# A change to a kernel

A Trainium2 kernel in Tile for eight cores. Each change is traced through the code before it is run; then its result is given, and at the end why.

## The inputs

From the reference program:

~~~python
D_MODEL = 2048
BATCH = 1
SEQ = 512
DEPTH = 1
GRID_W = 64
NA_HEADS = 16
NA_HEAD_DIM = 64
NA_WIDTH = NA_HEADS * NA_HEAD_DIM
NA_WIN_ROWS = 8
NA_WIN_COLS = 16
NA_QBLOCK_COLS = 16
NA_KBLOCK_COLS = NA_QBLOCK_COLS + NA_WIN_COLS
ML_HEADS = 4
ML_HEAD_DIM = 256
ML_WIDTH = ML_HEADS * ML_HEAD_DIM
ML_CHUNK = 128
CONV_WIDTH = 3
D_FF = 5504
LN_EPS = 1e-5
NEG_BIG = -1e30
DEEPNORM_ALPHA = (2 * DEPTH) ** 0.25
DEEPNORM_BETA = (8 * DEPTH) ** -0.25
IN_SIZES = (3 * NA_WIDTH, ML_WIDTH, ML_WIDTH, ML_WIDTH, ML_WIDTH, 4 * ML_HEADS, 2 * D_MODEL)
IN_WIDTH = sum(IN_SIZES)
IN_SPLIT_POINTS = tuple(int(v) for v in np.cumsum(IN_SIZES)[:-1])
kernel_name = "hybrid_natten_mlstm_convglu_deepnorm"
_drawn_inputs = setup_float32
def setup_float32(seed: int = 0) -> dict:
    key = jax.random.key(0)
    ks = jax.random.split(key, 20)
    f32 = jnp.float32
    nrm = lambda k, shape, sc: jax.random.normal(k, shape, f32) * sc
    L = DEPTH
    return {
        "x": nrm(ks[0], (BATCH, SEQ, D_MODEL), 1.0),
        "w_in": nrm(ks[1], (L, D_MODEL, IN_WIDTH), D_MODEL ** -0.5),
        "na_rpb": nrm(ks[2], (L, NA_HEADS, 2 * NA_WIN_ROWS - 1, 2 * NA_WIN_COLS - 1), 0.1),
        "ml_conv_w": nrm(ks[3], (L, CONV_WIDTH, 2 * ML_WIDTH), CONV_WIDTH ** -0.5),
        "ml_conv_b": nrm(ks[4], (L, 2 * ML_WIDTH), 0.02),
        "ml_igate_b": nrm(ks[5], (L, 2 * ML_HEADS), 0.1),
        "ml_fgate_b": jnp.linspace(3.0, 6.0, 2 * ML_HEADS, dtype=f32)[None, :] + nrm(ks[6], (L, 2 * ML_HEADS), 0.1),
        "ml_norm_w": 1.0 + nrm(ks[7], (L, ML_WIDTH), 0.1),
        "w_branch_na": nrm(ks[8], (L, NA_WIDTH, D_MODEL), NA_WIDTH ** -0.5),
        "w_branch_ml": nrm(ks[9], (L, ML_WIDTH, D_MODEL), ML_WIDTH ** -0.5),
        "w_out": nrm(ks[10], (L, D_MODEL, D_MODEL), D_MODEL ** -0.5 * DEEPNORM_BETA),
        "ln1_g": 1.0 + nrm(ks[11], (L, D_MODEL), 0.1),
        "ln1_b": nrm(ks[12], (L, D_MODEL), 0.02),
        "ffn_w_up": nrm(ks[13], (L, D_MODEL, 2 * D_FF), D_MODEL ** -0.5),
        "ffn_conv_w": nrm(ks[14], (L, CONV_WIDTH, D_FF), CONV_WIDTH ** -0.5),
        "ffn_conv_b": nrm(ks[15], (L, D_FF), 0.02),
        "ffn_w_down": nrm(ks[16], (L, D_FF, D_MODEL), D_FF ** -0.5 * DEEPNORM_BETA),
        "ln2_g": 1.0 + nrm(ks[17], (L, D_MODEL), 0.1),
        "ln2_b": nrm(ks[18], (L, D_MODEL), 0.02),
    }
def setup_float32(seed=0):
    import zlib
    import numpy as np
    out = dict(_drawn_inputs(seed))
    spreads = {}
    factors = {'na_rpb': 8.0,
     'ml_conv_b': 8.0,
     'ml_igate_b': 46.005,
     'ml_norm_w': 3.755,
     'ln1_b': 2.775,
     'ffn_conv_b': 8.0,
     'ln2_b': 2.856}
    for name, (base, spread) in spreads.items():
        noise = np.random.default_rng([zlib.crc32(name.encode()), seed]).standard_normal(out[name].shape)
        drawn = base * np.exp(spread * noise) if base else spread * noise
        out[name] = __import__('jax').numpy.asarray(drawn.astype(out[name].dtype))
    for name, factor in factors.items():
        out[name] = (out[name] * factor).astype(out[name].dtype)
    return out
def setup_inputs():
    return {k: jnp.asarray(v).astype(jnp.bfloat16) for k, v in setup_float32(0).items()}
~~~

## The kernel

This version passes the check below.

~~~python
import concourse.bass as bass
from concourse import mybir
from concourse.libnrt import PhysicalAddress
from concourse.kernels.custom_comms.operand import DstId, remote_transfer
from concourse.kernels.custom_comms.subchip_allgather import plan
BF = mybir.dt.bfloat16
F32 = mybir.dt.float32
A = mybir.ActivationFunctionType
OP = mybir.AluOpType
X = mybir.AxisListType.X
ds = bass.ds
GROUPS = [list(range(8))]
ALPHA = 2.0 ** 0.25
EPS = 1e-5
NEG = -1e30
def input_shard_spec():
    C = ("core_a", "core_b", "hbm")
    return {
        "x": (None, None, C),
        "na_rpb": (None, C, None, None),
        "w_branch_na": (None, None, C),
        "w_branch_ml": (None, None, C),
        "w_out": (None, C, None),
        "ffn_conv_w": (None, None, C),
        "ffn_conv_b": (None, C),
        "ffn_w_down": (None, C, None),
    }
def kernel(tc, ins, outs):
    nc = tc.nc
    V, S, G, T, SP = nc.vector, nc.scalar, nc.gpsimd, nc.tensor, nc.sync
    from contextlib import ExitStack
    ctx = ExitStack()
    with ctx:
        ET = mybir.EngineType
        ctx.enter_context(tc.manual_schedule(engines={ET.PE, ET.SP, ET.DVE, ET.Activation}))
        wp = ctx.enter_context(tc.sbuf_pool(name="wp", bufs=1))
        ps = ctx.enter_context(tc.psum_pool(name="ps", bufs=6))
        ptp = ctx.enter_context(tc.psum_pool(name="pt", bufs=2))
        dp = ctx.enter_context(tc.tile_pool(name="dr", bufs=1, space=bass.MemoryType.DRAM))
        def mm_tile(shape, dt=F32):
            return ps.tile(shape, dt, name="mm", tag="mm")
        def tp_tile(shape, dt=F32):
            return ptp.tile(shape, dt, name="tp", tag="tp")
        def after(later, earlier):
            tc.add_manual_dep(later.ins, earlier.ins.name,
                              mybir.DependencyInfo(mybir.DependencyClass.Sync, mybir.DependencyReason.DATA), reason="pace")
        sent = []
        def hold(nm):
            if sent:
                tc.hold_ready_signals(GROUPS, sent[-1], stream=nm)
        pair_plan = plan(2, 0)
        assert pair_plan == plan(2, 1)
        def pair_gather(dst, src, nm):
            with tc.collective(replica_groups=GROUPS, shared_outs=[dst[:]], sems=1, stream=nm) as cc:
                for arm in tc.SwitchCoreId([ET.Pool], n=128):
                    me = pair_plan[arm.pa.phys]
                    cc.remote_dma_fused([
                        remote_transfer(dst_ids=[DstId(rid=to.rid, pnc=to.pnc)], dma_engine_mask=w.engines,
                                        remote_sem=cc.sems[0].sem, src=src, dst=dst[:, me.rank])
                        for w in me.writes for to in [PhysicalAddress.from_phys(w.dst)]])
                cc.wait_inc(cc.sems[0], 16, acquire=[dst[:]])
        wz = wp.tile([128, 512], BF, name="wz")
        V.memset(wz[:].bitcast(F32), 0.0)
        wz2 = wp.tile([1, 2], BF, name="wz2")
        identf = wp.tile([128, 128], F32, name="identf")
        V.memset(identf[:], 0.0)
        G.affine_select(out=identf[:], in_=identf[:], pattern=[[-1, 128]], compare_op=OP.not_equal, fill=1.0, base=0, channel_multiplier=1)
        identb = wp.tile([128, 128], BF, name="identb")
        idc = V.tensor_copy(identb[:], identf[:])
        x_d = ins["x"][0]
        xa = wp.tile([128, 2, 1024], BF, name="xa", tag="bigA")
        xr = xa[:, 0].rearrange("p (c d) -> p c d", c=4)
        xs_ = xa[:, 1].rearrange("p (b t) -> p b t", b=2)
        xv = x_d.rearrange("(c p) d -> p c d", p=128)
        for h in range(2):
            S.dma_start(out=xr[:, 2 * h:2 * h + 2], in_=xv[:, 2 * h:2 * h + 2])
        rpb = wp.tile([1, 2, 2, 465], BF, name="rpb", tag="t12")
        S.dma_start(out=rpb[:, 0], in_=ins["na_rpb"][0].rearrange("h a b -> h (a b)").rearrange("(o h) n -> o h n", o=1))
        pid = SP.partition_id()
        win = ins["w_in"][0].rearrange("(k p) n -> p k n", p=128)
        w_qk = wp.tile([128, 16, 256], BF, name="w_qk", tag="w8")
        qkcol = 3072 + 256 * (pid // 2) + 1024 * (pid % 2)
        rows = wp.tile([34, 128], BF, name="rows")
        G.memset(rows[:], 0.0)
        chbase = 256 * (pid // 2) + 1024 * (pid % 2)
        wq_ld = []
        for b in range(2):
            for i in range(2):
                wq_ld.append(SP.dma_start(out=w_qk[:, b + 8 * i:8 * i + 8:2], in_=win[:, b + 8 * i:8 * i + 8:2, ds(qkcol, 256)]))
        gb16 = wp.tile([128, 16], BF, name="gb16")
        for i, nm in enumerate(("ml_igate_b", "ml_fgate_b")):
            v = ins[nm][0]
            SP.dma_start(out=gb16[:, 8 * i:8 * i + 8], in_=bass.AP(tensor=v.tensor, offset=v.offset, ap=[[0, 128], [1, 8]]))
        SP.dma_start(out=rows[0:6, :], in_=ins["ml_conv_w"][0].rearrange("i n -> i n")[:, ds(chbase, 256)].rearrange("i (j p) -> i j p", p=128))
        SP.dma_start(out=rows[6:8, :], in_=ins["ml_conv_b"][0:1, ds(chbase, 256)].rearrange("o (j p) -> (o j) p", p=128))
        w_vg = wp.tile([128, 16, 132], BF, name="w_vg", tag="w4")
        flying, gate = [], []
        def load(out, in_):
            ld = SP.dma_start(out=out, in_=in_)
            if gate:
                after(ld, gate.pop())
            if len(flying) >= 3:
                after(ld, flying[-3])
            flying.append(ld)
            return ld
        mhalf = wp.tile([128, 4], F32, name="mhalf")
        V.memset(mhalf[:], -0.5)
        vpid = V.partition_id()
        par = vpid % 2
        head = vpid // 2
        xT = wp.tile([128, 16, 512], BF, name="xT", tag="bigB")
        qk_ps = [mm_tile([128, 512]) for _ in range(2)]
        gb4 = wp.tile([128, 4], F32, name="gb4")
        def gate_cols():
            V.tensor_copy(w_vg[:, :, 128:132].rearrange("p k (a o) -> p k a o", o=1),
                          w_g16[:].rearrange("p k (a h) -> p k a h", h=4)[:, :, :, ds(head, 1)])
            V.tensor_copy(gb4[:].rearrange("p (a o) -> p a o", o=1),
                          gb16[:].rearrange("p (a h) -> p a h", h=4)[:, :, ds(head, 1)])
        wps = mm_tile([128, 512])
        def warm(n):
            for _ in range(n):
                T.matmul(wps[:], wz[:, 0:128], wz[:], start=True, stop=True)
        warm(3)
        ppid = T.partition_id()
        warm(4)
        def x_tr(h, b):
            pt = (tp_tile, mm_tile)[b]([128, 256], BF)
            for c in range(2):
                T.transpose(pt[:, c * 128:(c + 1) * 128], xr[:, 2 * h + c, b * 128:(b + 1) * 128], identb[:])
            return (V.tensor_copy, S.copy)[h](xs_[:, b, 256 * h:256 * h + 256], pt[:])
        x_tr(0, 0)
        x_tr(1, 0)
        warm(1)
        after(wq_ld[3], x_tr(0, 1))
        warm(4)
        for h in range(2):
            (V.tensor_copy, S.copy)[h](rpb[:, 1, h], rpb[:, 0, h, ::-1])
        xTv = xT[:].rearrange("p (r b) t -> p b r t", b=2)
        xorder = [(0, 0, 128), (0, 128, 256), (0, 256, 512), (1, 0, 256), (1, 256, 512)]
        def x_gather(pieces, nm):
            with tc.collective(replica_groups=GROUPS, shared_outs=[xTv[:, b, :, t0:t1] for b, t0, t1 in pieces], sems=len(pieces), stream=nm) as cc:
                incs = [cc.remote_dma_broadcast_einops(xTv[:, b, :, t0:t1], xs_[:, b, t0:t1], remote_sem=sem, repeat="R p f -> S p R f") for (b, t0, t1), sem in zip(pieces, cc.sems)]
                for (b, t0, t1), sem, inc in zip(pieces, cc.sems, incs):
                    cc.wait_inc(sem, inc, acquire=[xTv[:, b, :, t0:t1]])
                sent.append(cc.last_trigger.ins)
        def qk_mm(pieces):
            for b, t0, t1 in pieces:
                for k in range(b, 16, 2):
                    for j in range(2):
                        qm = T.matmul(qk_ps[j][:, t0:t1], w_qk[:, k, j * 128:(j + 1) * 128], xT[:, k, t0:t1], start=(k == 0 and t0 == 0), stop=(k == 15 and t1 == 512))
            return qm
        x_gather(xorder[:4], "xg")
        gate.append(qk_mm(xorder[:1]))
        x_tr(1, 1)
        x_gather(xorder[4:], "xh")
        xres = wp.tile([128, 4, 256], BF, name="xres")
        xg_trig = sent[-1]
        def pool_after(i, what=xg_trig):
            tc.add_manual_dep(i.ins, what.name, mybir.DependencyInfo(mybir.DependencyClass.NoSync, mybir.DependencyReason.DATA), reason="order on Pool")
        hold("xr")
        xres_f = xres[:].rearrange("p q f -> p (q f)")
        with tc.collective(replica_groups=GROUPS, shared_outs=[xres_f], sems=1, stream="xr") as cc:
            inc = cc.remote_dma_broadcast_einops(xres_f, xa[:, 0], remote_sem=cc.sems[0], rearrange="R (S a) d -> S (R a) d")
            cc.wait_inc(cc.sems[0], inc, acquire=[xres_f])
            sent.append(cc.last_trigger.ins)
        zp = wp.tile([1, 64], BF, name="zp")
        pool_after(G.memset(zp[:], 0.0))
        rpd = dp.tile([1, 992], BF, name="rpd")
        G.dma_start(out=rpd[:, 0:16], in_=zp[:, 0:16])
        G.dma_start(out=rpd[:, 946:992], in_=zp[:, 0:46])
        G.dma_start(out=rpd[:, 16:946], in_=rpb[:, 1].rearrange("o h n -> o (h n)"))
        m16 = wp.tile([16, 3, 32], BF, name="m16")
        pool_after(G.memset(m16[:], 0.0))
        for pat, a, b, step, base, cop in ((0, 0, 32, -1, 39, OP.is_ge), (0, 0, 16, 1, -23, OP.is_gt), (1, 0, 32, -1, 31, OP.is_ge),
                                           (1, 0, 32, 1, -15, OP.is_gt), (2, 16, 32, -1, 7, OP.is_ge), (2, 0, 32, 1, -7, OP.is_gt)):
            G.affine_select(out=m16[:, pat, a:b], in_=m16[:, pat, a:b], pattern=[[step, b - a]], compare_op=cop, fill=NEG, base=base, channel_multiplier=step)
        Tb = wp.tile([16, 3, 30, 32], BF, name="Tb", tag="t12")
        for pat in range(3):
            src = bass.AP(tensor=rpd[:].tensor, offset=rpd[:].offset + 8 * pat, ap=[[1, 16], [31, 30], [1, 32]])
            G.dma_start(out=Tb[:, pat], in_=src)
        onesb = wp.tile([128, 128], BF, name="onesb")
        V.memset(onesb[:], 1.0)
        tri = wp.tile([128, 2, 128], BF, name="tri")
        pool_after(G.affine_select(out=tri[:, 0], in_=onesb[:], pattern=[[1, 128]], compare_op=OP.is_ge, fill=0.0, base=0, channel_multiplier=-1))
        pool_after(G.affine_select(out=tri[:, 1], in_=onesb[:], pattern=[[-1, 128]], compare_op=OP.is_ge, fill=0.0, base=0, channel_multiplier=1))
        bigm = wp.tile([128, 2, 4, 512], BF, name="bigm", tag="br8")
        pool_after(G.memset(bigm[:].bitcast(F32), 0.0))
        G.affine_select(out=bigm[:, 0], in_=bigm[:, 0], pattern=[[-128, 4], [1, 512]], compare_op=OP.is_ge, fill=1e30, base=0, channel_multiplier=-1)
        G.affine_select(out=bigm[:, 1], in_=bigm[:, 1], pattern=[[128, 4], [-1, 512]], compare_op=OP.is_ge, fill=1e30, base=0, channel_multiplier=1)
        gpar = G.partition_id() % 2
        qk_mm(xorder[1:])
        w_g16 = wp.tile([128, 16, 16], BF, name="w_g16")
        load(w_g16[:], win[:, :, 7168:7184])
        for i in range(4):
            load(w_vg[:, 4 * i:4 * i + 4, 0:128], win[:, 4 * i:4 * i + 4, ds(5120 + pid * 128, 128)])
        w_na = wp.tile([128, 3, 16, 128], BF, name="w_na", tag="w12")
        w_o = wp.tile([128, 16, 256], BF, name="w_o", tag="wo8")
        def load_na(n):
            for i in range(2):
                load(w_na[:, n, 8 * i:8 * i + 8], win[:, 8 * i:8 * i + 8, ds(n * 1024 + pid * 128, 128)])
        def rows_ld(i):
            SP.dma_start(out=rows[8 + 6 * i:13 + 6 * i, :], in_=ins["ffn_conv_w"][0, i:i + 1, 0:640].rearrange("o (j p) -> (o j) p", p=128))
            SP.dma_start(out=rows[13 + 6 * i:14 + 6 * i, 0:48], in_=ins["ffn_conv_w"][0, i:i + 1, 640:688])
        load_na(1)
        for i in range(3):
            rows_ld(i)
        load_na(0)
        SP.dma_start(out=rows[26:31, :], in_=ins["ffn_conv_b"][0:1, 0:640].rearrange("o (j p) -> (o j) p", p=128))
        SP.dma_start(out=rows[31:32, 0:48], in_=ins["ffn_conv_b"][0:1, 640:688])
        SP.dma_start(out=rows[32:34, :], in_=ins["ml_norm_w"][0:1, ds(256 * (pid // 2), 256)].rearrange("o (j p) -> (o j) p", p=128))
        load_na(2)
        for i in range(2):
            load(w_o[:, 8 * i:8 * i + 8], win[:, 8 * i:8 * i + 8, ds(6144 + 256 * (pid // 2), 256)])
        gate_cols()
        cprm_ps = tp_tile([128, 8], BF)
        T.transpose(cprm_ps[:], rows[0:8, :], identb[0:8, 0:8])
        cprm = wp.tile([128, 8], F32, name="cprm")
        V.tensor_copy(cprm[:], cprm_ps[:])
        mx_ctx = ExitStack()
        mx = mx_ctx.enter_context(tc.sbuf_pool(name="mx", bufs=1))
        qk_s = mx.tile([128, 3, 512], BF, name="qk_s")
        v_s = qk_s[:, 2].rearrange("p (c d) -> p c d", d=128)
        tab = mx.tile([1, 1], F32, name="tab")
        cvs = mx.tile([128, 2, 512], F32, name="cvs", tag="c4", bufs=2)
        for j in range(2):
            S.activation(cvs[:, j], qk_ps[j][:], A.Identity, bias=cprm[:, 6 + j:7 + j], scale=cprm[:, 2 + j:3 + j])
        th_ = mx.tile([128, 2, 512], F32, name="th_", tag="c4", bufs=2)
        for j in range(2):
            V.scalar_tensor_tensor(cvs[:, j, 1:512], qk_ps[j][:, 0:511], cprm[:, 0 + j:1 + j], cvs[:, j, 1:512], OP.mult, OP.add)
            V.scalar_tensor_tensor(cvs[:, j, 0:511], qk_ps[j][:, 1:512], cprm[:, 4 + j:5 + j], cvs[:, j, 0:511], OP.mult, OP.add)
            S.activation(th_[:, j], cvs[:, j], A.Tanh, scale=0.5)
        for j in range(2):
            V.scalar_tensor_tensor(qk_s[:, j], th_[:, j], 1.0, cvs[:, j], OP.add, OP.mult)
        gt = mx.tile([128, 4, 4], F32, name="gt")
        pvs = [mm_tile([128, 132]) for _ in range(3)] + [tp_tile([128, 132])]
        for i in range(4):
            for c in range(4):
                for k in range(4 * i, 4 * i + 4):
                    T.matmul(pvs[c][:], xT[:, k, c * 128:(c + 1) * 128], w_vg[:, k], start=(k == 0), stop=(k == 15))
                if i == 3:
                    S.copy(v_s[:, c], pvs[c][:, 0:128])
                    gtl = V.tensor_tensor(gt[:, :, c], pvs[c][:, 128:132], gb4[:], OP.add)
        qkp = mx.tile([128, 2, 1536], BF, name="qkp")
        pair_gather(qkp, qk_s[:].rearrange("p j t -> p (j t)"), "qkv")
        for pat in range(3):
            tadd = G.tensor_tensor(Tb[:, pat], Tb[:, pat], m16[:, pat:pat + 1].broadcast_to([16, 30, 32]), OP.add)
            after(tadd, gtl)
            sent.append(tadd.ins)
        Td = dp.tile([16, 6, 480], BF, name="Td")
        td = G.dma_start(out=Td[:], in_=Tb[:].rearrange("q a (h d) k -> q (a h) (d k)", h=2))
        Ball = wp.tile([128, 6, 256], BF, name="Ball")
        SP.dma_start(out=Ball[:], in_=bass.AP(tensor=Td[:].tensor, offset=Td[:].offset, ap=[[32, 8], [2880, 16], [480, 6], [1, 256]]))
        w_mg = wp.tile([128, 2, 16, 256], BF, name="w_mg", tag="w16")
        for n in range(2):
            for i in range(2):
                load(w_mg[:, n, 8 * i:8 * i + 8], win[:, 8 * i:8 * i + 8, ds(7184 + 2048 * n + pid * 256, 256)])
        wup = ins["ffn_w_up"][0].rearrange("(k p) n -> p k n", p=128)
        w_up = wp.tile([128, 16, 2, 640], BF, name="w_up")
        def load_up(n, i):
            for h in (4 * i, 4 * i + 2):
                load(w_up[:, h:h + 2, n], wup[:, h:h + 2, ds(5504 * n + pid * 688, 640)])
        load_up(0, 0)
        w_rm = wp.tile([128, 16, 128], BF, name="w_rm", tag="w4")
        w_br = wp.tile([128, 2, 8, 256], BF, name="w_br", tag="br8")
        load(w_br[:, 0], ins["w_branch_na"][0].rearrange("(k p) n -> p k n", p=128))
        load(w_br[:, 1], ins["w_branch_ml"][0].rearrange("(k p) n -> p k n", p=128))
        w_db = wp.tile([128, 2, 2048], BF, name="w_db", tag="w8")
        wdn = ins["ffn_w_down"][0]
        az = mx.tile([128, 2, 4], F32, name="az")
        V.scalar_tensor_tensor(az[:], gt[:, 2:4], -1.0, gt[:, 2:4], OP.mult, OP.max)
        S.activation(az[:], az[:], A.Exp, scale=-1.0)
        S.activation(az[:], az[:], A.Ln, bias=1.0)
        S.activation(tab[:], onesb[0:1, 0:1], A.Exp)
        for n in range(2):
            V.memset(w_rm[:, :, 64 * n + 48:64 * n + 64].bitcast(F32), 0.0)
        lfcs = mx.tile([128, 2, 2, 4], F32, name="lfcs")
        lf, cs = lfcs[:, 0], lfcs[:, 1]
        V.scalar_tensor_tensor(lf, gt[:, 2:4], 0.0, az[:], OP.min, OP.subtract)
        V.memset(cs, 0.0)
        zer = mx.tile([128, 4], F32, name="zer")
        V.memset(zer[:], 0.0)
        V.tensor_tensor_scan(cs[:, 0, 1:4], lf[:, 0, 0:3], zer[:, 0:3], 0.0, OP.add, OP.add)
        V.tensor_tensor_scan(cs[:, 1, 0:3][:, ::-1], lf[:, 1, 1:4][:, ::-1], zer[:, 0:3], 0.0, OP.add, OP.add)
        def parts(src, shape, nm):
            out = mx.tile([128, 3] + shape, BF, name=nm)
            rest = mx.tile([128] + shape, F32, name=nm + "r")
            V.tensor_copy(out[:, 0], src)
            V.tensor_tensor(rest[:], src, out[:, 0], OP.subtract)
            V.tensor_copy(out[:, 1], rest[:])
            V.tensor_tensor(out[:, 2], rest[:], out[:, 1], OP.subtract)
            return out
        lc3 = parts(lfcs[:], [2, 2, 4], "lc3")
        kst = [0, 8, 24, 32]
        qn = mx.tile([128, 4, 8, 16], BF, name="qn")
        kn = mx.tile([128, 512], BF, name="kn")
        vn = mx.tile([128, 4, 8, 32], BF, name="vn")
        def na_mm(pn, n, ks):
            for k in ks:
                T.matmul(pn[:], w_na[:, n, k], xT[:, k], start=(k == 0), stop=(k == 15))
        pk = mm_tile([128, 512])
        na_mm(pk, 1, range(16))
        V.tensor_copy(kn[:], pk[:])
        pq = mm_tile([128, 512])
        na_mm(pq, 0, range(2))
        bp = tp_tile([128, 2, 3, 4])
        for d in range(2):
            T.matmul(bp[:, d], tri[:, d], lc3[:, :, 0, d], start=True, stop=False)
            T.matmul(bp[:, d], onesb[:], lc3[:, :, 1, d], start=False, stop=True)
        bc = mx.tile([128, 2, 4], F32, name="bc")
        V.tensor_reduce(bc[:], bp[:].rearrange("p d s c -> p d c s"), axis=X, op=OP.add)
        av = mx.tile([128, 2, 4], F32, name="av")
        V.tensor_tensor(av[:], gt[:, 0:2], bc[:], OP.subtract)
        av2 = mx.tile([128, 2, 2, 4], BF, name="av2")
        V.tensor_copy(av2[:, 0], av[:])
        V.tensor_tensor(av2[:, 1], av[:], av2[:, 0], OP.subtract)
        na_mm(pq, 0, range(2, 6))
        mb = mx.tile([128, 2, 512], F32, name="mb", tag="c4", bufs=2)
        mbh = mx.tile([128, 2, 256], F32, name="mbh")
        dw = mx.tile([128, 2, 4, 256], F32, name="dw")
        lo = mx.tile([128, 1], F32, name="lo")
        V.memset(lo[:], -3e38)
        for d in range(2):
            pa = mm_tile([128, 512])
            for i in range(4):
                for s in range(2):
                    T.matmul(pa[:, i * 128:(i + 1) * 128], av2[:, s, d, i:i + 1].broadcast_to([128, 128]), identb[:], start=(s == 0), stop=(s == 1))
            if d == 0:
                V.tensor_tensor_scan(mb[:, d], pa[:], lo[:].broadcast_to([128, 512]), -3e38, OP.max, OP.max)
            else:
                V.tensor_tensor_scan(mb[:, d, ::-1], pa[:, ::-1], lo[:].broadcast_to([128, 512]), -3e38, OP.max, OP.max)
        V.tensor_copy(mbh[:], mb[:, :, ds(par * 256, 256)])
        v2 = mx.tile([128, 4, 257], BF, name="v2")
        V.memset(v2[:, :, 256:257], 1.0)
        for r in range(2):
            S.copy(v2[:, :, r * 128:(r + 1) * 128], qkp[:, r, 1024:1536].rearrange("p (c d) -> p c d", d=128))
        for d in range(2):
            mk = mx.tile([128, 4, 256], F32, name="mk", tag="c4", bufs=2)
            mkl = (V, G)[d].tensor_tensor(mk[:], mbh[:, d:d + 1].broadcast_to([128, 4, 256]), bigm[:, d, :, ds((par, gpar)[d] * 256, 256)], OP.add)
            if d == 1:
                tc.add_manual_dep(mkl.ins, td.ins.name, mybir.DependencyInfo(mybir.DependencyClass.NoSync, mybir.DependencyReason.DATA), reason="order on Pool")
            for i in range(4):
                S.activation(dw[:, d, i], mk[:, i], A.Exp, bias=av[:, d, i:i + 1], scale=-1.0)
        dg = mx.tile([128, 4, 128], F32, name="dg")
        mc = mx.tile([128, 2, 2], F32, name="mc")
        V.tensor_tensor(dg[:], mbh[:].rearrange("p d (u t) -> p (d u) t", t=128), identf[:].rearrange("p (o t) -> p o t", o=1).broadcast_to([128, 4, 128]), OP.mult)
        V.tensor_reduce(mc[:].rearrange("p d u -> p (d u)"), dg[:], axis=X, op=OP.add)
        na_mm(pq, 0, range(6, 16))
        S.activation(qn[:].rearrange("p j r c -> p r j c"), pq[:].rearrange("p (r j c) -> p r j c", j=4, c=16), A.Copy, scale=0.125)
        pw = mx.tile([128, 2, 4, 256], BF, name="pw", tag="c4", bufs=2)
        sp_ = [mm_tile([128, 2, 256]) for _ in range(2)]
        for i in range(4):
            for j in range(2):
                T.matmul(sp_[i // 2][:, i % 2], qkp[:, 1, j * 512 + i * 128:j * 512 + (i + 1) * 128], qkp[:, 0, ds((ppid % 2) * 256 + j * 512, 256)], start=(j == 0), stop=(j == 1))
        for d in range(2):
            for ii in range(2):
                V.scalar_tensor_tensor(pw[:, d, 2 * ii:2 * ii + 2], sp_[ii][:], 1.0 / 64.0, dw[:, d, 2 * ii:2 * ii + 2], OP.mult, OP.mult)
        emt = mx.tile([128, 2, 2], F32, name="emt")
        V.tensor_tensor(emt[:], mc[:], bc[:, :, ds(par * 2, 2)], OP.add)
        S.activation(emt[:], emt[:], A.Exp, scale=-1.0)
        pv_ = mm_tile([128, 512])
        na_mm(pv_, 2, range(16))
        ysend = wp.tile([128, 2, 512], BF, name="ysend")
        vb = mx.tile([128, 4, 2, 128], BF, name="vb")
        kgrid = kn[:].rearrange("p (r c) -> p r c", c=64)
        sps = {}
        def na_scores(jp):
            for h in range(2):
                sps[jp, h] = mm_tile([128, 2, 256])
            for jj in range(2):
                j = jp * 2 + jj
                for h in range(2):
                    T.matmul(sps[jp, h][:, jj], qn[64 * h:64 * h + 64, j].rearrange("p r c -> p (r c)"),
                             kgrid[64 * h:64 * h + 64, :, kst[j]:kst[j] + 32], start=True, stop=True)
        pes, sms = {}, {}
        def na_exp(jp, h):
            nm = mx.tile([128, 2], F32, name="nm", bufs=2)
            sb = mx.tile([128, 2, 256], F32, name="sb", tag="c4", bufs=2)
            for jj in range(2):
                pat = (0, 1, 1, 2)[jp * 2 + jj]
                V.tensor_tensor_reduce(sb[:, jj], sps[jp, h][:, jj], Ball[:, pat * 2 + h, ::-1], -1.0, 3e38, OP.add, OP.min, nm[:, jj:jj + 1])
            sm = sms[jp, h] = mx.tile([128, 2], F32, name="sm", bufs=4)
            pe = pes[jp, h] = mx.tile([128, 2, 256], BF, name="pe", bufs=4)
            for jj in range(2):
                S.activation(pe[:, jj], sb[:, jj], A.Exp, scale=-1.0, bias=nm[:, jj:jj + 1], accum_out=sm[:, jj:jj + 1])
        def na_div(jp, h):
            sm, pe = sms[jp, h], pes[jp, h]
            V.reciprocal(sm[:], sm[:])
            for jj in range(2):
                if (jp, h) != (1, 1):
                    V.tensor_scalar(pe[:, jj], pe[:, jj], sm[:, jj:jj + 1], None, OP.mult)
                else:
                    S.activation(pe[:, jj], pe[:, jj], A.Copy, scale=sm[:, jj:jj + 1])
        def na_pv(jp, h):
            pt = tp_tile([128, 4, 128], BF)
            for jj in range(2):
                for hf in range(2):
                    T.transpose(pt[:, jj * 2 + hf], pes[jp, h][:, jj, hf * 128:(hf + 1) * 128], identb[:])
            pT = mx.tile([128, 4, 128], BF, name="pT", bufs=2)
            V.tensor_copy(pT[:], pt[:])
            return pT
        def na_out(jp, h, pT):
            for jj in range(2):
                j = jp * 2 + jj
                for hf in range(2):
                    T.matmul(po[64 * h:64 * h + 64, j], vb[:, j, hf, 64 * h:64 * h + 64], pT[:, jj * 2 + hf], start=(hf == 0), stop=(hf == 1))
        hns, mvs = [], []
        pnu = {}
        def ml_mm(u):
            pn = pnu[u] = [mm_tile([128, 257]) for _ in range(2)]
            for d in range(2):
                for i in range(4):
                    T.matmul(pn[d][:], pw[:, d, i, u * 128:(u + 1) * 128], v2[:, i], start=(i == 0), stop=(i == 3))
        def ml_post(u):
            pn = pnu[u]
            den = mx.tile([128, 2], F32, name="den", bufs=2)
            for d in range(2):
                V.scalar_tensor_tensor(den[:, d:d + 1], pn[d][:, 256:257], -1.0, emt[:, d, u:u + 1], OP.mult, OP.max)
            for d in range(2):
                V.tensor_tensor(den[:, d:d + 1], pn[d][:, 256:257], den[:, d:d + 1], OP.max)
            V.reciprocal(den[:], den[:])
            h1 = mx.tile([128, 256], F32, name="h1", bufs=2)
            S.activation(h1[:], pn[0][:, 0:256], A.Copy, scale=den[:, 0:1])
            hh = mx.tile([128, 256], F32, name="hh", bufs=2)
            V.scalar_tensor_tensor(hh[:], pn[1][:, 0:256], den[:, 1:2], h1[:], OP.mult, OP.add)
            s6 = mx.tile([128, 6], F32, name="s6", bufs=2)
            V.bn_stats(s6[:], hh[:])
            mv = mx.tile([128, 2], F32, name="mvh", bufs=2)
            V.bn_aggr(mv[:], s6[:])
            V.tensor_scalar(mv[:, 1:2], mv[:, 1:2], EPS, None, OP.add)
            G.tensor_tensor(mv[:, 1:2], mv[:, 1:2], mhalf[:, 0:1], OP.pow)
            mvs.append((hh, mv))
        def vb_t(jp):
            pt = tp_tile([128, 4, 128], BF)
            for jj in range(2):
                for hf in range(2):
                    j = jp * 2 + jj
                    T.transpose(pt[:, jj * 2 + hf], vn[:, j, hf * 4:hf * 4 + 4].rearrange("p r c -> p (r c)"), identb[:])
            S.copy(vb[:, jp * 2:jp * 2 + 2].rearrange("p a b d -> p (a b) d"), pt[:])
        thg = wp.tile([128, 4, 512], F32, name="thg", tag="t12")
        pns = {}
        def merge_gate(hf, n, fs=(0, 1), ks=range(16)):
            if fs[0] == 0 and ks[0] == 0:
                pns[hf, n] = mm_tile([128, 2, 256])
            pn = pns[hf, n]
            for f in fs:
                for k in ks:
                    T.matmul(pn[:, f], w_mg[:, n, k, f * 128:(f + 1) * 128], xT[:, k, hf * 256:(hf + 1) * 256], start=(k == 0), stop=(k == 15))
            if fs[-1] == 1 and ks[-1] == 15:
                S.activation(thg[:, n * 2:n * 2 + 2, hf * 256:(hf + 1) * 256], pn[:], A.Tanh, scale=0.5)
        for j in range(4):
            S.copy(vn[:, j], pv_[:].rearrange("p (r c) -> p r c", c=64)[:, :, kst[j]:kst[j] + 32])
        ml_mm(0)
        ml_mm(1)
        ml_post(0)
        vb_t(0)
        vb_t(1)
        w_ou = wp.tile([128, 2, 2048], BF, name="w_ou", tag="w12")
        for i in range(2):
            load(w_ou[:, i], ins["w_out"][0, i * 128:(i + 1) * 128, :])
        ml_post(1)
        na_scores(0)
        for u in range(2):
            hns.append(mx.tile([128, 256], BF, name="hn", bufs=2))
        for u in range(2):
            hh, mv = mvs[u]
            V.tensor_scalar(hns[u][:], hh[:], mv[:, 0:1], mv[:, 1:2], OP.subtract, OP.mult)
            na_exp(0, u)
        og = mx.tile([128, 2, 256], F32, name="og")
        po_ = mm_tile([128, 2, 256])
        for j in range(2):
            if j == 1:
                na_scores(1)
                prm_ps = tp_tile([128, 34], BF)
                T.transpose(prm_ps[:], rows[:], identb[0:34, 0:34])
                prm = wp.tile([128, 34], F32, name="prm")
                V.tensor_copy(prm[:], prm_ps[:])
                nwh = mx.tile([128, 2], F32, name="nwh")
                V.tensor_scalar(nwh[:], prm[:, 32:34], 0.5, None, OP.mult)
            for k in range(16):
                T.matmul(po_[:, j], w_o[:, k, j * 128:(j + 1) * 128], xT[:, k, ds((ppid % 2) * 256, 256)], start=(k == 0), stop=(k == 15))
        S.activation(og[:], po_[:], A.Tanh, scale=0.5)
        na_exp(1, 0)
        na_exp(1, 1)
        na_div(0, 0)
        na_div(0, 1)
        merge_gate(0, 0, (0,))
        merge_gate(0, 0, (1,), range(3))
        pTs = {}
        pTs[0, 0] = na_pv(0, 0)
        for j in range(2):
            V.tensor_scalar(og[:, j], og[:, j], nwh[:, j:j + 1], nwh[:, j:j + 1], OP.mult, OP.add)
        merge_gate(0, 0, (1,), range(3, 8))
        yall = wp.tile([128, 2, 8, 512], BF, name="yall", tag="bigA")
        def send_y(b, nm):
            hold(nm)
            with tc.collective(replica_groups=GROUPS, shared_outs=[yall[:, b]], sems=1, stream=nm) as cc:
                inc = cc.remote_dma_broadcast_einops(yall[:, b], ysend[:, b], remote_sem=cc.sems[0], repeat="R p f -> S p R f")
                cc.wait_inc(cc.sems[0], inc, acquire=[yall[:, b]])
                sent.append(cc.last_trigger.ins)
                return cc.last_trigger
        pth = tp_tile([128, 2, 256], BF)
        for u in range(2):
            for j in range(2):
                T.transpose(pth[:, j, u * 128:(u + 1) * 128], hns[u][:, j * 128:(j + 1) * 128], identb[:])
        for j in range(2):
            V.tensor_tensor(ysend[:, 1, j * 256:(j + 1) * 256], pth[:, j], og[:, j], OP.mult)
        send_y(1, "ym")
        na_div(1, 0)
        na_div(1, 1)
        pTs[0, 1] = na_pv(0, 1)
        merge_gate(0, 0, (1,), range(8, 16))
        po = mm_tile([128, 4, 128])
        na_out(0, 0, pTs[0, 0])
        pTs[1, 0] = na_pv(1, 0)
        na_out(0, 1, pTs[0, 1])
        merge_gate(0, 1, (0,), range(8))
        pTs[1, 1] = na_pv(1, 1)
        merge_gate(0, 1, (0,), range(8, 16))
        na_out(1, 0, pTs[1, 0])
        na_out(1, 1, pTs[1, 1])
        yn = ysend[:, 0].rearrange("p (r j q) -> p j r q", j=4, q=16)
        for j in range(4):
            E = (V.tensor_copy, S.copy)[j % 2]
            E(yn[:, j], po[:, j].rearrange("p (r q) -> p r q", q=16))
        trig = send_y(0, "yn")
        gate.append(trig)
        for i in range(1, 4):
            load_up(0, i)
        lnv = wp.tile([128, 4, 256], BF, name="lnv")
        for i, nm in enumerate(("ln1_g", "ln1_b", "ln2_g", "ln2_b")):
            v = ins[nm][0]
            SP.dma_start(out=lnv[:, i], in_=bass.AP(tensor=v.tensor, offset=v.offset, ap=[[256, 8], [0, 16], [1, 256]]))
        for n in range(2):
            load(w_rm[:, :, 64 * n:64 * n + 48], wup[:, :, ds(5504 * n + pid * 688 + 640, 48)])
        for i in range(4):
            load_up(1, i)
        merge_gate(0, 1, (1,))
        d16 = wp.tile([128, 16], F32, name="d16")
        V.tensor_reduce(d16[:], identf[:].rearrange("p (g t) -> p t g", t=16), axis=X, op=OP.add)
        sel = wp.tile([128, 2, 32], BF, name="sel")
        V.memset(sel[:], 0.0)
        for h in range(2):
            V.tensor_copy(sel[:, h, 16 * h:16 * h + 16], d16[:])
        e8 = wp.tile([128, 128], F32, name="e8")
        V.tensor_scalar(e8[:].rearrange("p (c t) -> p c t", t=16), d16[:].rearrange("p (o t) -> p o t", o=1).broadcast_to([128, 8, 16]), 1.0 / 2048, None, OP.mult)
        eps2 = wp.tile([128, 2], F32, name="eps2")
        V.memset(eps2[:, 0:1], 0.0)
        V.memset(eps2[:, 1:2], 256 * EPS)
        e8b = wp.tile([128, 128], BF, name="e8b")
        V.tensor_copy(e8b[:], e8[:])
        mx_ctx.close()
        px = ctx.enter_context(tc.sbuf_pool(name="px", bufs=1, reuse_waits="tile"))
        w_da = px.tile([128, 4, 2048], BF, name="w_da")
        x1 = px.tile([128, 4, 256], F32, name="x1")
        ri2 = wp.tile([128, 2, 2048], BF, name="ri2", tag="wo8")
        ro2 = wp.tile([128, 2, 2048], BF, name="ro2", tag="w16")
        x1T = wp.tile([128, 4, 8, 256], BF, name="x1T", tag="bigB")
        ros = {}
        def reduce_add(q, ri, nm):
            ros[q] = px.tile([128, 256], BF, name="rc", bufs=2)[:]
            hold(nm)
            with tc.collective(replica_groups=GROUPS, shared_outs=[ros[q]], shared_ins=[ri], sems=1, stream=nm) as cc:
                inc = cc.remote_dma_broadcast_einops(ros[q], ri.rearrange("p (c f) -> p c f", c=8), remote_sem=cc.sems[0], reduce="R (S t) c f -> S (c t) f", op=OP.add)
                cc.wait_inc(cc.sems[0], inc, acquire=[ros[q]])
                sent.append(cc.last_trigger.ins)
                rs_trig.append(cc.last_trigger)
        def reduce_send(q, ri, nm, a=0, b=2048):
            if a == 0:
                ros[q] = ro2[:, q % 2] if nm[:2] == "rd" or q > 1 else px.tile([128, 2048], BF, name="roe")[:]
            ri, ro = ri[:, a:b], ros[q][:, a:b]
            hold(nm)
            with tc.collective(replica_groups=GROUPS, shared_outs=[ro], sems=1, stream=nm) as cc:
                inc = cc.remote_dma_broadcast_einops(ro, ri, remote_sem=cc.sems[0], rearrange="R (S a) d -> S (R a) d")
                cc.wait_inc(cc.sems[0], inc, acquire=[ro])
                sent.append(cc.last_trigger.ins)
                rs_trig.append(cc.last_trigger)
        lns = {}
        def resid_parts(q):
            xhl = px.tile([128, 2, 256], BF, name="xhl")
            V.tensor_scalar(xhl[:, 0], x1[:, q], ALPHA, None, OP.mult)
            V.scalar_tensor_tensor(xhl[:, 1], x1[:, q], ALPHA, xhl[:, 0], OP.mult, OP.subtract)
            return xhl
        def last_start(xhl):
            pr = tp_tile([128, 256])
            for i in range(2):
                T.matmul(pr[:], identb[:], xhl[:, i], start=(i == 0), stop=False)
            m2 = tp_tile([128, 2])
            T.matmul(m2[:], e8[:], eps2[:], start=True, stop=False)
            return pr, m2
        def last_sum(q, pr, m2):
            ro = ros[q]
            for i in range(4):
                for h in range(2):
                    T.matmul(pr[32 * i:32 * i + 32], sel[:, h], ro[:, i * 512 + h * 256:i * 512 + h * 256 + 256], start=False, stop=(h == 1))
            xs = px.tile([128, 256], F32, name="xs", bufs=2)
            sq = px.tile([128, 256], F32, name="sq")
            mv = px.tile([128, 2], F32, name="mv", bufs=2)
            S.activation(sq[:], pr[:], A.Square, accum_out=mv[:, 1:2])
            V.tensor_scalar(xs[:], pr[:], 1.0, None, OP.mult, OP.add, accum_out=mv[:, 0:1])
            lns[q] = (xs, mv, m2)
        def reduce_sum(q, resid, last=False):
            ro = ros[q]
            if ro.shape[1] == 256:
                pr = ro
            else:
                pr = tp_tile([128, 256])
                for h in range(2):
                    for i in range(4):
                        T.matmul(pr[32 * i:32 * i + 32], sel[:, h], ro[:, i * 512 + h * 256:i * 512 + h * 256 + 256], start=(h == 0), stop=(h == 1))
            xs = px.tile([128, 256], F32, name="xs", bufs=2)
            sq = px.tile([128, 256], F32, name="sq")
            mv = px.tile([128, 2], F32, name="mv", bufs=2)
            V.scalar_tensor_tensor(xs[:], resid, ALPHA, pr[:], OP.mult, OP.add, accum_out=mv[:, 0:1])
            V.tensor_tensor_reduce(sq[:], xs[:], xs[:], 1.0, 256 * EPS, OP.mult, OP.add, mv[:, 1:2])
            mvb = None
            if not last:
                mvb = px.tile([128, 2, 2], BF, name="mvb", bufs=2)
                V.tensor_copy(mvb[:, 0], mv[:])
                V.tensor_tensor(mvb[:, 1], mv[:], mvb[:, 0], OP.subtract)
            lns[q] = (xs, mv, mvb)
        def norm(q, gi, out, behind=None):
            xs, mv, mvb = lns[q]
            m2 = mvb if q == 3 and gi == 2 else tp_tile([128, 2])
            if m2 is mvb:
                T.matmul(m2[:], e8[:], mv[:], start=False, stop=True)
            elif mvb is None:
                T.matmul(m2[:], e8[:], mv[:], start=True, stop=True)
            else:
                for i in range(2):
                    T.matmul(m2[:], e8b[:], mvb[:, i], start=(i == 0), stop=(i == 1))
            nv = px.tile([128, 1], F32, name="nv", bufs=2)
            V.tensor_scalar(nv[:], m2[:, 0:1], m2[:, 0:1], m2[:, 1:2], OP.mult, OP.subtract)
            V.tensor_scalar(nv[:], nv[:], -1.0, EPS, OP.mult, OP.max)
            pw2 = G.tensor_tensor(nv[:], nv[:], mhalf[:, 0:1], OP.pow)
            if behind:
                tc.add_manual_dep(pw2.ins, behind.name, mybir.DependencyInfo(mybir.DependencyClass.NoSync, mybir.DependencyReason.DATA), reason="order on Pool")
            V.scalar_tensor_tensor(xs[:], xs[:], m2[:, 0:1], lnv[:, gi], OP.subtract, OP.mult)
            V.scalar_tensor_tensor(out, xs[:], nv[:], lnv[:, gi + 1], OP.mult, OP.add)
        mixT = px.tile([128, 2, 512], BF, name="mixT")
        pbs = {}
        def ml_branch(q):
            pb = pbs[q] = mm_tile([128, 4, 128])
            for f in range(2):
                for r in range(8):
                    o = (r % 2) * 256 + (q % 2) * 128
                    T.matmul(pb[:, 2 + f], w_br[:, 1, r, f * 128:(f + 1) * 128], yall[:, 1, 2 * (r // 2) + q // 2, o:o + 128], start=(r == 0), stop=(r == 7))
        def na_branch(q):
            tq = slice(q * 128, (q + 1) * 128)
            pb = pbs[q]
            for f in range(2):
                for r in range(8):
                    T.matmul(pb[:, f], w_br[:, 0, r, f * 128:(f + 1) * 128], yall[:, 0, r, q * 128:(q + 1) * 128], start=(r == 0), stop=(r == 7))
            mt = px.tile([128, 4, 128], F32, name="mt", bufs=2)
            V.scalar_tensor_tensor(mt[:], thg[:, :, tq], 1.0, pb[:], OP.add, OP.mult)
            V.tensor_tensor(mixT[:, :, tq], mt[:, 0:2], mt[:, 2:4], OP.add)
        def out_proj(q):
            tq = slice(q * 128, (q + 1) * 128)
            ri = ri2[:, q % 2]
            for d in range(4):
                pw_ = mm_tile([128, 512])
                for f in range(2):
                    T.matmul(pw_[:], mixT[:, f, tq], w_ou[:, f, d * 512:(d + 1) * 512], start=(f == 0), stop=(f == 1))
                if d % 2 == 0:
                    S.mul(ri[:, d * 512:(d + 1) * 512], pw_[:], 0.5)
                else:
                    V.tensor_scalar(ri[:, d * 512:(d + 1) * 512], pw_[:], 0.5, None, OP.mult)
            (reduce_send if q == 0 else reduce_add)(q, ri, f"rs{q}")
        x1bs = {}
        rs_trig = []
        def ln1(q):
            norm(q, 0, x1[:, q])
            x1b = x1bs[q] = px.tile([128, 256], BF, name="x1b", bufs=2)
            V.tensor_copy(x1b[:], x1[:, q])
        def ln1_send(q):
            x1b = x1bs[q]
            pt = tp_tile([128, 2, 128], BF)
            for u in range(2):
                T.transpose(pt[:, u], x1b[:, u * 128:(u + 1) * 128], identb[:])
            xsd = px.tile([128, 8, 2, 16], BF, name="xsd", bufs=2)
            V.tensor_copy(xsd[:].rearrange("p c u t -> p u c t"), pt[:].rearrange("p u (c t) -> p u c t", t=16))
            hold(f"ag{q}")
            with tc.collective(replica_groups=GROUPS, shared_outs=[x1T[:, q]], sems=1, stream=f"ag{q}") as cc:
                inc = cc.remote_dma_broadcast_einops(x1T[:, q], xsd[:].rearrange("p c u t -> p (c u t)"), remote_sem=cc.sems[0], repeat="R p f -> S p R f")
                cc.wait_inc(cc.sems[0], inc, acquire=[x1T[:, q]])
                sent.append(cc.last_trigger.ins)
        ml_branch(0)
        merge_gate(1, 0, (0,))
        merge_gate(1, 0, (1,), range(3))
        ml_branch(1)
        na_branch(0)
        merge_gate(1, 0, (1,), range(3, 16))
        out_proj(0)
        na_branch(1)
        merge_gate(1, 1, (0,), range(13))
        out_proj(1)
        merge_gate(1, 1, (0,), range(13, 16))
        reduce_sum(0, xres[:, 0])
        merge_gate(1, 1, (1,))
        ml_branch(2)
        ln1(0)
        na_branch(2)
        ml_branch(3)
        na_branch(3)
        ln1_send(0)
        reduce_sum(1, xres[:, 1], last=True)
        out_proj(2)
        ln1(1)
        out_proj(3)
        gate.append(rs_trig[-1])
        load(w_db[:, 0], wdn[512:640, :])
        load(w_db[0:48, 1], wdn[640:688, :])
        load(w_db[64:112, 1], wdn[640:688, :])
        for j in range(4):
            load(w_da[:, j], wdn[j * 128:(j + 1) * 128, :])
        gx = wp.tile([128, 6, 514], F32, name="gx", tag="t12")
        V.memset(gx[:, :, 0:1], 0.0)
        V.memset(gx[:, :, 513:514], 0.0)
        hv = wp.tile([128, 2, 6, 512], BF, name="hv", tag="bigA")
        vx, hid = hv[:, 0], hv[:, 1]
        xk = x1T[:].rearrange("p q r (k t) -> p (q r) k t", t=16)
        UPS = ((0, 8), (8, 16), (16, 25), (25, 32))
        def conv(j, w0, w1):
            P = 128 if j < 5 else 48
            n = w1 - w0
            cw = lambda i: prm[0:P, 8 + 6 * i + j:9 + 6 * i + j]
            cv = px.tile([128, 144], F32, name="cvx", bufs=2)
            V.tensor_scalar(cv[0:P, 0:n], gx[0:P, j, w0 + 1:w1 + 1], cw(1), prm[0:P, 26 + j:27 + j], OP.mult, OP.add)
            V.scalar_tensor_tensor(cv[0:P, 0:n], gx[0:P, j, w0:w1], cw(0), cv[0:P, 0:n], OP.mult, OP.add)
            V.scalar_tensor_tensor(cv[0:P, 0:n], gx[0:P, j, w0 + 2:w1 + 2], cw(2), cv[0:P, 0:n], OP.mult, OP.add)
            return cv
        def gelu(j, w0, w1, cv):
            P = 128 if j < 5 else 48
            n = w1 - w0
            ga = px.tile([128, 144], BF, name="ga", bufs=2)
            S.activation(ga[0:P, 0:n], cv[0:P, 0:n], A.Gelu)
            return ga
        def glu(j, w0, w1, ga):
            n = w1 - w0
            if j < 5:
                V.tensor_tensor(hid[:, j, w0:w1], ga[:, 0:n], vx[:, j, w0:w1], OP.mult)
            else:
                for b in (0, 64):
                    V.tensor_tensor(hid[b:b + 48, j, w0:w1], ga[0:48, 0:n], vx[64:112, j, w0:w1], OP.mult)
        def up(q, mid=None):
            u0, u1 = UPS[q]
            t0, t1 = 16 * u0, 16 * u1
            w0, w1 = (0 if q == 0 else t0 - 1), (512 if q == 3 else t1 - 1)
            last = None
            for n, j in enumerate((5, 0, 1, 2, 3, 4)):
                pg = mm_tile([128, 2, t1 - t0])
                if j < 5:
                    for g in range(2):
                        for k in range(16):
                            T.matmul(pg[:, g], w_up[:, k, g, j * 128:(j + 1) * 128], xk[:, u0:u1, k, :], start=(k == 0), stop=(k == 15))
                    S.copy(gx[:, j, 1 + t0:1 + t1], pg[:, 0])
                    S.copy(vx[:, j, t0:t1], pg[:, 1])
                else:
                    for k in range(16):
                        T.matmul(pg[:, 0], w_rm[:, k], xk[:, u0:u1, k, :], start=(k == 0), stop=(k == 15))
                    S.copy(gx[0:48, j, 1 + t0:1 + t1], pg[0:48, 0])
                    V.tensor_copy(vx[64:112, j, t0:t1], pg[64:112, 0])
                if last:
                    ga = gelu(last[0], w0, w1, last[1])
                cv = conv(j, w0, w1)
                if last:
                    glu(last[0], w0, w1, ga)
                last = (j, cv)
                if mid and n in mid:
                    mid[n]()
            glu(j, w0, w1, gelu(j, w0, w1, cv))
            if mid and 6 in mid:
                mid[6]()
        def down(q):
            tq = slice(q * 128, (q + 1) * 128)
            ri = ri2[:, q % 2]
            pds = [mm_tile([128, 512]) for _ in range(4)]
            outs_ = [(pds[d][:], 512 * d, 512 * d + 512) for d in range(4)]
            if q == 3:
                ph = mm_tile([128, 256])
                outs_[3:] = [(pds[3][:, 0:256], 1536, 1792), (ph[:], 1792, 2048)]
            for n, (p, lo_, hi_) in enumerate(outs_):
                b = 64 * (n % 2)
                T.matmul(p, hid[b:b + 48, 5, tq], w_db[b:b + 48, 1, lo_:hi_], start=True, stop=False)
            wj = lambda j: w_da[:, j] if j < 4 else w_db[:, 0]
            for dd in (outs_[0:2], outs_[2:]):
                for j in range(3):
                    for p, lo_, hi_ in dd:
                        T.matmul(p, hid[:, j, tq], wj(j)[:, lo_:hi_], start=False, stop=False)
            for n, (p, lo_, hi_) in enumerate(outs_):
                for j in (3, 4):
                    T.matmul(p, hid[:, j, tq], wj(j)[:, lo_:hi_], start=False, stop=(j == 4))
                (V.tensor_copy if n == 3 or (n == 1 and q < 3) else S.copy)(ri[:, lo_:hi_], p)
            if q < 3:
                reduce_add(q, ri, f"rd{q}")
        oq = outs[0][0].rearrange("(q n) d -> q n d", q=4)
        fins, falls = {}, {}
        def norm2(q):
            fins[q] = px.tile([128, 256], BF, name="fin", bufs=2)
            norm(q, 2, fins[q][:], sent[-1] if q == 3 else None)
        def gather_send(cc, q, a, b, sem):
            f8 = falls[q][:].rearrange("p (c f) -> p c f", c=8)
            return cc.remote_dma_broadcast_einops(f8[:, a:b], fins[q][16 * a:16 * b], remote_sem=sem, repeat="R (c t) f -> S (R t) c f", sizes={"c": b - a})
        def new_fall(q):
            falls[q] = px.tile([128, 2048], BF, name="fall", bufs=2)
        def gather(q, parts=((0, 8),)):
            new_fall(q)
            fall = falls[q]
            f8 = fall[:].rearrange("p (c f) -> p c f", c=8)
            hold(f"fi{q}")
            with tc.collective(replica_groups=GROUPS, shared_outs=[fall[:]], sems=len(parts), stream=f"fi{q}") as cc:
                incs = [gather_send(cc, q, a, b, sem) for (a, b), sem in zip(parts, cc.sems)]
                for (a, b), sem, inc in zip(parts, cc.sems, incs):
                    cc.wait_inc(sem, inc, acquire=[f8[:, a:b]])
                sent.append(cc.last_trigger.ins)
        LAST = ((0, 2), (2, 4), (4, 6), (6, 8))
        def store(q, behind=None):
            fall = falls[q]
            if q == 3:
                for i, (a, b) in enumerate(LAST):
                    (SP, S)[i % 2].dma_start(out=oq[q][:, 256 * a:256 * b], in_=fall[:, 256 * a:256 * b])
                return
            for h in range(2):
                st = SP.dma_start(out=oq[q, 64 * h:64 * h + 64], in_=fall[64 * h:64 * h + 64])
                if behind:
                    after(st, behind)
        def finish_q(q):
            norm2(q)
            gather(q)
            store(q)
        up(0, {0: lambda: ln1_send(1), 1: lambda: reduce_sum(2, xres[:, 2]), 2: lambda: reduce_sum(3, xres[:, 3]), 3: lambda: ln1(2), 4: lambda: ln1(3)})
        xhl3 = resid_parts(3)
        up(1, {0: lambda: ln1_send(2), 2: lambda: ln1_send(3)})
        down(0)
        up(2, {2: lambda: reduce_sum(0, x1[:, 0]), 4: lambda: finish_q(0)})
        down(1)
        down(2)
        up(3, {0: lambda: reduce_sum(1, x1[:, 1]), 2: lambda: finish_q(1), 3: lambda: reduce_sum(2, x1[:, 2], last=True), 5: lambda: (norm2(2), gather(2))})
        down(3)
        pr3 = last_start(xhl3)
        ros[3] = ro2[:, 1]
        hold("rs3")
        with tc.collective(replica_groups=GROUPS, shared_outs=[ros[3]], sems=4, stream="rs3") as cc:
            cols = [slice(512 * h, 512 * h + 512) for h in range(4)]
            incs = [cc.remote_dma_broadcast_einops(ros[3][:, c], ri2[:, 1, c], remote_sem=sem, rearrange="R (S a) d -> S (R a) d") for c, sem in zip(cols, cc.sems)]
            for c, sem, inc in zip(cols, cc.sems, incs):
                cc.wait_inc(sem, inc, acquire=[ros[3][:, c]])
            sent.append(cc.last_trigger.ins)
            last_sums = cc.last_trigger
        store(2, last_sums)
        last_sum(3, *pr3)
        norm2(3)
        gather(3, LAST)
        store(3)
~~~

## The check

Each version is built for the chip and then run in the instruction-level simulator with its race detector on. The run must end, and the outputs must be finite and agree with the reference within bounds. A version can fail by a data race, a semaphore race, a deadlock, NaN or inf, wrong values, a read of memory that it has not written, or a refusal by the build. The simulator fills memory that was never written with NaN and refuses most reads of bytes that still belong to an earlier tile. Tile gives a tile its slot at its first write; tiles of one tag take their slots in the order in which the code first writes them, while other ready work may be reordered; a deadlock over slots is found when the kernel is built.

## Change 1, to the kernel above

~~~diff
--- before.py
+++ after.py
@@ -702,10 +702,10 @@
         ml_branch(3)
         na_branch(3)
         ln1_send(0)
-        reduce_sum(1, xres[:, 1], last=True)
+        reduce_sum(1, xres[:, 1])
         out_proj(2)
+        out_proj(3)
         ln1(1)
-        out_proj(3)
         gate.append(rs_trig[-1])
         load(w_db[:, 0], wdn[512:640, :])
         load(w_db[0:48, 1], wdn[640:688, :])
@@ -827,7 +827,7 @@
             norm2(q)
             gather(q)
             store(q)
-        up(0, {0: lambda: ln1_send(1), 1: lambda: reduce_sum(2, xres[:, 2]), 2: lambda: reduce_sum(3, xres[:, 3]), 3: lambda: ln1(2), 4: lambda: ln1(3)})
+        up(0, {1: lambda: (ln1_send(1), reduce_sum(2, xres[:, 2])), 2: lambda: reduce_sum(3, xres[:, 3]), 3: lambda: ln1(2), 4: lambda: ln1(3)})
         xhl3 = resid_parts(3)
         up(1, {0: lambda: ln1_send(2), 2: lambda: ln1_send(3)})
         down(0)
~~~

### Trace

1. The hunks.
 - Hunk 1a drops `last=True` from `reduce_sum(1, ...)`. This touches tag `mvb` (px, bufs=2), and `norm(1, 0, ...)` takes the `e8b` path in place of `e8`.
 - Hunk 1b moves `out_proj(3)` ahead of `ln1(1)`. This touches tags `mm` and `tp`, `ri2[:, 1]`, `rc`, stream `rs3`, and the order on PE, DVE, ACT and Pool.
 - Hunk 2 moves `ln1_send(1)` from mid slot 0 to slot 1 of `up(0)`, still ahead of `reduce_sum(2)`. This touches `tp`, `xsd`, `x1b` and stream `ag1`.

2. Are the operands of the new `norm(1)` path legal and written? `reduce_sum` now runs `V.tensor_copy(mvb[:, 0], mv[:])` and the subtract into `mvb[:, 1]`. `norm` then issues two matmuls, `e8b[:]` [128,128] BF against `mvb[:, i]` [128,2] BF, with start on i=0 and stop on i=1. `e8b` comes from `V.tensor_copy(e8b[:], e8[:])`, ahead of `mx_ctx.close()`. Its entries are 0 and 1/2048, a power of two, so bf16 loses nothing. The high and low halves of `mv` keep about 16 bits, the form q=0 takes. For a mean square near 1 that is an error of about 1e-5, small beside bf16 output.

3. Does `mvb` run short of slots? First writes go q0 to slot 0, q1 to slot 1, q2 to slot 0, q3 to slot 1. q2 needs the matmuls of `ln1(0)`, and q3 those of `ln1(1)`; both precede `up(0)` on PE. The tag already had two slots, so no bytes are added. `xs` has the same chain: q3 takes slot 1 in mid 2, after `ln1(1)` has been issued on DVE; q1's `mv` is last read in `reduce_sum(1)`.

4. Can `out_proj(3)` stall for a slot now that `ln1(1)` follows it? Its four `mm` tiles follow four from `out_proj(2)` in six slots. The first two may use slots freed from earlier tiles, the next two wait for evacuations of `out_proj(2)` by `S.mul` and `V.tensor_scalar`. Those stand earlier on ACT and DVE and need PE results and the end of rs0's read of `ri2[:, 0]`. None waits on `ln1(1)`.

5. Does `rc` close a cycle? rs1 holds slot 0, rs2 slot 1, rs3 slot 0 again. The last reader of rs1's tile is `V.scalar_tensor_tensor(xs[:], resid, ALPHA, pr[:], ...)` inside `reduce_sum(1)`, still ahead of `out_proj(2)`. Thus rs3's buffer can be declared ready without `ln1(1)`.

6. Is `ri2[:, 1]` overwritten while rs1 still reads it? `shared_ins=[ri]` registers rs1's sources, and `out_proj(3)` writes the same slice. Did `ln1(1)` provide the order before? Its results order DVE after a local Pool pow, while the d=0 and d=2 pieces are written by ACT through `S.mul`, which no result of `ln1(1)` gated. The move therefore removes no ordering that all four pieces had; the ordering comes from the registered access.

7. Pool and the signals. The `sent` order was ag0, rs2, rs3, ag1 and remains so, because `ln1` sends nothing. `hold("rs3")` still follows rs2 and `hold("ag1")` still follows rs3; `gate.append(rs_trig[-1])` still takes rs3. The pow of `ln1(1)` depends on `nv` from DVE, now behind the evacuations of `out_proj(3)`. Those need nothing from that pow. The rs3 trigger needs nothing from that pow, nor the pow anything from rs3, so pow and rs3 close no cycle in either Pool order.

8. The `tp` tag: pr0, m2 of q0, pt of ag0, m2 of q1, pt of ag1, m2 of q2. m2 of q1 needs q0's m2 consumed by `ln1(0)`. pt of ag1 needs the copy to `xsd` in `ln1_send(0)`. m2 of q2 needs `ln1(1)`'s DVE reads. All precede on their queues. `reduce_sum(2)` adds no `tp` tile because `ro.shape[1] == 256`.

9. Does the later `ln1_send(1)` starve a reader? `up(0)` reads `xk[:, 0:8]`, which is q=0 alone. The first read of x1T[:, 1] is in `up(1)`, with `(8, 16)`, after mid 1. `x1b`: q1 sits in slot 1; q3 rewrites it in `ln1(3)` at mid 4, after the transposes of mid 1. `xsd` uses slot 1 for ag1, untouched before. Mid tuple evaluation runs both calls in order, and key 0 being absent is handled by `n in mid`.

10. Nothing found fails. The riskiest access is the earlier overwrite of `ri2[:, 1]` against rs1's remote reads; `shared_ins=[ri]` closes it, together with the observation that ACT's writes were never gated by `ln1(1)`. The forecast is that the version ends correctly.

Verdict before the run: it passes the check (chance of passing: 88 in 100).

### Result

The version failed with a data race.

~~~text
concourse.bass_interp.WorkerRaceCondition: Worker process crashed during simulation: 2 (exit code 1), 3 (exit code 1), 4 (exit code 1), 5 (exit code 1), 6 (exit code 1), 7 (exit code 1)
Worker 2 raised bass_rust.RaceCondition: Multi-core race on ri2_1111: prior op issued by core 6, current op issued by core 1 (detected on core 1)
WRITE(ri2_1111) without proper synchronization with prior op READ(ri2_1111) that updates collective_2_88 to 24, but this WRITE only waited on collective_2_88 >= 16.
Prior Instruction I-1279 :  PL RemoteDMABroadcastHostgenTriggerAnt wait:S[monotonic_248]>=R[Pool_monotonic_248_cnt] out=[dt.bfloat16@rc_1274_set:[[256, 128], [1, 256]]] in=[dt.bfloat16@ri2_1111_set+2048:[[4096, 128], [1, 2048]]] contiguous_bytes=512 remote_sem=103 remote_sem_name=collective_2_88 local_sem_update=SyncUpdate(sync_type='semaphore', id=113, ant_name='DMAHOSTGEN2_88', update_mode='sem-add-imm', update_value=16, update_reg=None) src_stride_d=4194304 src_stride_i=262144 src_stride_j=512 dst_stride_s=0 dst_stride_i=262144 dst_stride_j=4194304 dim_i=16 dim_j=8 dst_shared=False cce=1 cc [cut]
Current Instruction I-1446 : ACT Activation wait:S[PE_88]>=636 out=[dt.bfloat16@ri2_1111_set+2048:[[4096, 128], [1, 512]]] in=[dt.float32@mm_1443_set:[[512, 128], [1, 512]], 0, 0.5, 0] func=ActivationFunctionType.Identity  update:S[Activation_88]++1 layer=timed_kernel
Prior Instruction Traceback:
File "kernel.py", line 695, in kernel
out_proj(1)
File "kernel.py", line 667, in out_proj
(reduce_send if q == 0 else reduce_add)(q, ri, f"rs{q}")
File "kernel.py", line 563, in reduce_add
inc = cc.remote_dma_broadcast_einops(ros[q], ri.rearrange("p (c f) -> p c f", c=8), remote_sem=cc.sems[0], reduce="R (S t) c f -> S (c t) f", op=OP.add)
~~~

## Trying a fix

Core 6 pulls its slice of core 1's `ri2[:, 1]` for rs1 and raises `collective_2_88` to 24. Core 1's ACT write, columns 0 to 511, so `S.mul` at d=0 of `out_proj(3)`, was ordered only behind 16. rs1's reads come to 64, but `wait_inc` acquires only `ros[q]`; `shared_ins=[ri]` makes no local write wait. The DVE pieces stand behind `reduce_sum(1)`, which reads `rc`. ACT had its order through PE: the matmul of `ln1(1)` consumed `mv`, and the matmuls of `out_proj(3)` followed it. Moving `out_proj(3)` ahead of `ln1(1)` removed that chain, contrary to steps 6 and 10. A repair must make later writes of `ri` wait for rs1's count. Declaring this in `reduce_add` keeps the move and covers the `rs` and `rd` reductions alike.

~~~diff
--- before.py
+++ after.py
@@ -562,5 +562,5 @@
             with tc.collective(replica_groups=GROUPS, shared_outs=[ros[q]], shared_ins=[ri], sems=1, stream=nm) as cc:
                 inc = cc.remote_dma_broadcast_einops(ros[q], ri.rearrange("p (c f) -> p c f", c=8), remote_sem=cc.sems[0], reduce="R (S t) c f -> S (c t) f", op=OP.add)
-                cc.wait_inc(cc.sems[0], inc, acquire=[ros[q]])
+                cc.wait_inc(cc.sems[0], inc, acquire=[ros[q]], acquire_for_writing=[ri])
                 sent.append(cc.last_trigger.ins)
                 rs_trig.append(cc.last_trigger)
~~~

Each later writer of `ri` is now ordered behind the full count of 64, on ACT as on DVE. No count or space changes. rs1 is sent before `out_proj(2)` and needs nothing from `out_proj(3)`, so the wait closes no cycle. The later reductions are already behind `reduce_sum` and a norm matmul. The remaining risks are how the build takes both acquire lists in one call, and a semaphore race at the added wait on a reused slot; both look small. Chance of passing: 84 in 100.

The patched version passed the check.

The run confirms that declaring `ri` in `acquire_for_writing` closes the race and that the build takes both lists; the patched version was not run on a chip. It is a cure: a rewrite waits for rs1's count, no more than the reuse needs. ACT's d=0 and d=2 copies give up running ahead of that count. Putting `ln1(1)` back before `out_proj(3)` would restore the old chain, but gives up the move.

## Why change 1 failed

A `reduce=` broadcast is a pull, so the source may be rewritten only after the peers' counted reads, and a declared wait that does not name the source does not by itself make a rewrite of it wait. The Trainium skill's tensor-engine page says matmuls complete in program order; that order carried the wait of DVE's read of `rc` on to ACT before.

On a chip a late peer could read overwritten bytes, since no printed line orders its pull before the ACT write; whether timing hides this is not run.

The trace in hindsight. Step 6 posed the right question and closed it wrongly. "the d=0 and d=2 pieces are written by ACT through `S.mul`, which no result of `ln1(1)` gated" overlooks PE: those copies read `pw_`, whose matmuls were queued behind the statistics matmul. It then took `shared_ins=[ri]` for an order on rewrites.

Step 4 showed that the evacuations of `out_proj(2)` do not wait on `ln1(1)`, but did not ask what the d=0 copy of `out_proj(3)` still waits on. Step 10 rests on step 6 and repeats the error.

To carry over. When work is moved past a step that consumed a `reduce=` result, find for each engine that rewrites the pulled source a chain back to an access in `acquire=` or `acquire_for_writing=`, including chains through the PE queue. `shared_ins` alone did not order the rewrite here.
